# A change to a kernel

A Trainium2 kernel in raw Bass. Each change is traced through the code before it is run; then its result is given, and at the end why.

## The inputs

From the reference program:

~~~python
D_MODEL = 1024
BATCH = 1
SEQ = 512
DEPTH = 1
CTX_LEN = 256
GRID_W = 64
N_SUBLAYERS = 3
D_FF = 2816
FFN_HALF = 0.5
GLA_HEADS = 4
GLA_DK = 64
GLA_DV = 128
GLA_GATE_RANK = 16
GLA_GATE_NORMALIZER = 16.0
HGRN_HEADS = 4
HGRN_DK = 128
HGRN_DV = 128
GLA_QK = GLA_HEADS * GLA_DK
GLA_V = GLA_HEADS * GLA_DV
HGRN_K = HGRN_HEADS * HGRN_DK
HGRN_V = HGRN_HEADS * HGRN_DV
MIX_WIDTH = GLA_V + HGRN_V
IN_SPLITS = (GLA_QK, GLA_QK, GLA_V, GLA_V, GLA_GATE_RANK, GLA_GATE_RANK, HGRN_K, HGRN_K, HGRN_K, HGRN_V, HGRN_V)
IN_WIDTH = sum(IN_SPLITS)
CHUNK = 32
LN_EPS = 1e-5
NORM_EPS = 1e-6
POS_THETA = 10000.0
DN_ALPHA = (2.0 * DEPTH) ** 0.25
DN_BETA = (8.0 * DEPTH) ** -0.25
kernel_name = "hybrid_gla_hgrn2_dit_layer"
_drawn_inputs = setup_inputs
def setup_inputs(seed: int = 0) -> dict:
    key = jax.random.key(seed)
    ks = jax.random.split(key, 24)
    f32 = jnp.float32
    def w(k, shape, fan_in, scale=1.0):
        return jax.random.normal(k, shape, f32) * (scale * fan_in ** -0.5)
    def noise(k, shape, scale):
        return jax.random.normal(k, shape, f32) * scale
    n_mod = 3 * N_SUBLAYERS
    return {
        "x": jax.random.normal(ks[0], (BATCH, SEQ, D_MODEL), f32),
        "c": jax.random.normal(ks[1], (BATCH, D_MODEL), f32),
        "ctx": jax.random.normal(ks[2], (BATCH, CTX_LEN, D_MODEL), f32),
        "c_ctx": jax.random.normal(ks[3], (D_MODEL,), f32),
        "w_ada": w(ks[4], (DEPTH, D_MODEL, n_mod * D_MODEL), D_MODEL, 0.5),
        "b_ada": noise(ks[5], (DEPTH, n_mod * D_MODEL), 0.02),
        "ln_gain": 1.0 + noise(ks[6], (DEPTH, N_SUBLAYERS, D_MODEL), 0.05),
        "ln_bias": noise(ks[7], (DEPTH, N_SUBLAYERS, D_MODEL), 0.02),
        "ffn1_w_in": w(ks[8], (DEPTH, D_MODEL, 2 * D_FF), D_MODEL),
        "ffn1_w_out": w(ks[9], (DEPTH, D_FF, D_MODEL), D_FF, DN_BETA),
        "w_mix_in": w(ks[10], (DEPTH, D_MODEL, IN_WIDTH), D_MODEL),
        "gla_a2_fwd": w(ks[11], (DEPTH, GLA_GATE_RANK, GLA_QK), GLA_GATE_RANK),
        "gla_a2_bwd": w(ks[12], (DEPTH, GLA_GATE_RANK, GLA_QK), GLA_GATE_RANK),
        "gla_a_bias_fwd": noise(ks[13], (DEPTH, GLA_QK), 0.1),
        "gla_a_bias_bwd": noise(ks[14], (DEPTH, GLA_QK), 0.1),
        "hgrn_lb_logits": noise(ks[15], (2, DEPTH + 1, HGRN_K), 0.1),
        "gla_norm_gain": 1.0 + noise(ks[16], (DEPTH, GLA_DV), 0.05),
        "hgrn_norm_gain": 1.0 + noise(ks[17], (DEPTH, HGRN_DV), 0.05),
        "w_mix_out": w(ks[18], (DEPTH, MIX_WIDTH, D_MODEL), MIX_WIDTH, DN_BETA),
        "ffn2_w_in": w(ks[19], (DEPTH, D_MODEL, 2 * D_FF), D_MODEL),
        "ffn2_w_out": w(ks[20], (DEPTH, D_FF, D_MODEL), D_FF, DN_BETA),
    }
def setup_inputs(seed=0):
    import zlib
    import numpy as np
    out = dict(_drawn_inputs(seed))
    spreads = {}
    factors = {'ctx': 7.275,
     'c_ctx': 8.0,
     'b_ada': 5.222,
     'gla_a2_fwd': 3.587,
     'gla_a_bias_fwd': 8.0,
     'gla_a_bias_bwd': 8.0,
     'hgrn_lb_logits': 8.0,
     'gla_norm_gain': 8.0,
     'hgrn_norm_gain': 8.0}
    for name, (base, spread) in spreads.items():
        noise = np.random.default_rng([zlib.crc32(name.encode()), seed]).standard_normal(out[name].shape)
        drawn = base * np.exp(spread * noise) if base else spread * noise
        out[name] = jnp.asarray(drawn.astype(out[name].dtype))
    for name, factor in factors.items():
        out[name] = (out[name] * factor).astype(out[name].dtype)
    return out
~~~

## The kernel

This version passes the check below. Parts that the changes do not touch are left out, as marked.

~~~python
from contextlib import ExitStack
import concourse.bass as bass
from concourse import mybir
F32 = mybir.dt.float32
F32R = mybir.dt.float32r
I32 = mybir.dt.int32
ALU = mybir.AluOpType
ACT = mybir.ActivationFunctionType
P = 128
D = 1024
KT = D // P
FF = 2816
# ... lines 13 to 16 left out
CHUNK = 32
CPT = P // CHUNK
# ... lines 19 to 24 left out
R_BADA, R_GBIAS, R_LB, R_GAIN, R_C = 0, 72, 76, 92, 94
N_ROWS = 110
SLOT = 8 * 256
ADA_FIRST, ADA_BLOCKS, ADA_SLOTS = 8, 36, 6
ADA_SEQ = [0, 4, 1, 5, 2, 6, 3, 7] + list(range(8, ADA_BLOCKS))
# ... lines 30 to 47 left out
    jobs.extend(("V", v, ab) for v in range(2) for ab in range(2))
    jobs.append(("LR",))
    for g, (kind, _) in enumerate(GROUPS):
        jobs.extend(("mix", g, name) for name in (("q", "gate0", "k", "gate1") if kind == "G" else
                                                  ("q", "f0", "gate0", "f1")))
    jobs.extend(("early", ks) for ks in range(2))
    jobs.extend((("mo", 1, 0), ("mo", 0, 1), ("mo", 1, 1)))
    ffn("L2")
    return jobs
JOBS = weight_jobs()
JOB = {key: i for i, key in enumerate(JOBS)}
def last_out_job(key):
    tag, part, half, _ = key
    return JOB["mo", half, 1] if tag == "M" else JOB[tag, "out", part, half, len(OUT_STEPS[FFN_PARTS[tag][part]]) - 1]
L2_FIRST = JOB["L2", "in", 0, 0]
def slot_of(i):
# ... lines 64 to 69 stand in the diff
def counted(keys):
    return {key: i for i, key in enumerate(keys)}
def out_keys(tag):
    tiles = TC if tag == "C" else TL
    return [(tag, part, half, i) for part in range(len(FFN_PARTS[tag])) for half in range(2) for i in range(tiles)]
MERGED_ORDER = [(0, 0), (0, 1), (1, 0), (1, 1), (0, 2), (1, 2), (0, 3), (1, 3)]
Y = counted(out_keys("L1") + out_keys("C") + [("M", 0, half, i) for half, i in MERGED_ORDER] + out_keys("L2"))
LAST_TILE = {"L1": TL - 1, "C": TC - 1, "M": TL - 1, "L2": TL - 1}
YS = counted([key for key in Y if key[3] != LAST_TILE[key[0]]])
HID = counted([(tag, part, j) for tag in ("L1", "C", "L2") for part, n in enumerate(FFN_PARTS[tag]) for j in range(n)])
PRE = counted([("ctx", 0, i) for i in range(TC)] + [("lat", 1, i) for i in range(TL)]
              + [("ctx", 1, i) for i in range(TC)] + [("lat", 2, i) for i in range(TL)])
POST = counted([("lat", 0, i) for i in range(TL)] + [("ctx", 0, i) for i in range(TC)]
               + [("lat", s, i) for s in (1, 2) for i in range(TL)])
STAT = counted([("pre", "lat", 0, i) for i in range(TL)] + [("pre", "ctx", 0, i) for i in range(TC)]
               + [("post", "lat", 0, i) for i in range(TL)] + [("pre", "lat", 1, i) for i in range(TL)]
# ... lines 86 to 107 left out
def build(nc, t, out):
    with ExitStack() as ctx:
        def sb(name, shape, dt=F32, where=ctx):
            return where.enter_context(nc.sbuf_tensor(name, shape, dt))
        def sem(name):
            return ctx.enter_context(nc.semaphore(name))
# ... lines 114 to 118 left out
        ones = sb("ones", [P, P])
        cols = sb("cols", [P, N_ROWS])
        mods = sb("mods", [P, 72, 2])
        scale1 = sb("scale1", [P, KT, 2])
# ... lines 123 to 125 left out
        c_cols = sb("c_cols", [P, KT, CHUNK])
        quad_sum = sb("quad_sum", [P, 2])
# ... lines 128 to 136 left out
        a2 = [sb(f"a2_{d}", [32, 256]) for d in range(2)]
        dn = [sb(f"dn{d}", [P, NH]) for d in range(2)]
        fq = [sb(f"fq{d}", [P, NH]) for d in range(2)]
        fu = [sb(f"fu{d}", [P, NH]) for d in range(2)]
        em = [sb(f"em{d}", [P, 1]) for d in range(2)]
        dec = [sb(f"dec{d}", [P, TL]) for d in range(2)]
        sb("w_offset", [P, 120])
        with ExitStack() as s0:
            w_raw = [sb(f"w_raw{s}", [P, SLOT], F32, s0) for s in range(2)]
            w_hi = [sb(f"w_hi{s}", [P, SLOT], F32R, s0) for s in range(2)]
            w_lo = [sb(f"w_lo{s}", [P, SLOT], F32R, s0) for s in range(2)]
            gain_bias_b = sb("gain_bias_b", [P, 2, D], F32, s0)
            gate_b = sb("gate_b", [P, D], F32, s0)
            xn = sb("xn", [P, D], F32, s0)
            hfull0 = sb("hfull", [P, KT, P], F32, s0)
            with ExitStack() as s3:
# ... lines 153 to 159 stand in the diff
                    prow = sb("prow", [8, W], F32, s1)
                    pcol = sb("pcol", [P, W], F32, s1)
                    tri = sb("tri", [P, 2, P], F32, s1)
# ... lines 163 to 168 stand in the diff
                    between_h = [sb(f"h_full{i}", [P, KT, P], F32, s1) for i in range(1, TL)]
                    between_xn = sb("xn_other", [P, D], F32, s1)
                    between_sq = sb("x_squares", [P, D], F32, s1)
                with ExitStack() as s1:
                    hid_last = [sb(f"hid_{x}_last", [P, 11, W], F32R, s1) for x in ("hi", "lo")]
            with ExitStack() as s3:
                w_hi.append(sb("w_hi2", [P, SLOT], F32R, s3))
                sb("glu_place", [P, 2, W], F32, s3)
                w_lo.append(sb("w_lo2", [P, SLOT], F32R, s3))
        gain_b, bias_b = gain_bias_b[:, 0, :], gain_bias_b[:, 1, :]
        for block in (xc, gain_bias_b):
            ada_slots.append(block[:, :, :].rearrange("p a (b c) -> p (a b) c", c=256))
        sums = small[:, 0:3 * TL].rearrange("p (a b) -> p a b", b=3)
        mod_k = hfull0[:, :, :].rearrange("p (a b) c -> p a (b c)", a=2)
        first_row = glu[:, 0, :]
        first_xn = xn[:, :], hfull0[:, :, :].rearrange("p a b -> p (a b)")
# ... lines 185 to 194 left out
            Q = [beside[5][:, i * SEQ:(i + 1) * SEQ] for i in range(2)]
            def per_direction(d):
                return (sb(f"tail{d}", [P, TOK], F32, s2), sb(f"tail_u{d}", [P, 3 * P], F32, s2),
                        sb(f"kinv{d}", [P, SEQ], F32, s2), sb(f"qdec{d}", [P, SEQ], F32, s2),
                        sb(f"qstate{d}", [P, SEQ], F32, s2))
            set0 = per_direction(0)
            attT = [sb(f"attT{d}", [P, TL, P], F32, s2) for d in range(2)]
            ktok = sb("ktok", [P, 5, P], F32, s2)
            St = sb("state", [P, TL, P], F32, s2)
            sb("unused", [P, 256], F32, s2)
            mT = sb("mT", [P, KT, SEQ], F32, s2)
            vtok = sb("vtok", [P, TT, D], F32, s2)
            set1 = per_direction(1)
            gates = [sb(f"gate{i}", [P, SEQ], F32, s2) for i in range(4)]
            lr = sb("lr", [32, TOK], F32, s2)
            SQ = sb("squares", [P, SEQ], F32, s2)
# ... lines 211 to 218 stand in the diff
        def x_of(what, i):
            return xl[:, i, :] if what == "lat" else xc[:, i, :]
        def stat_col(what, i):
            return i if what == "lat" else TL + i
        def is_last(q):
            return q >= PRE["lat", 2, 0]
        def h_full(q):
            i = q - PRE["lat", 2, 0]
            return (between_h[i - 1] if i > 0 else hfull0)[:, :, :]
        def x_norm(q):
            return (between_xn if is_last(q) and (q - PRE["lat", 2, 0]) % 2 else xn)[:, :]
        def hidden_bank(tag, part, j):
            return 6 if (tag, part, j) == ("L2", 0, 2) else 2 * (j % 2)
        def turn_banks(q):
            if is_last(q):
                return (0, 1) if q == PRE["lat", 2, 1] else (4, 5)
            return (5, 6) if q < PRE["ctx", 1, 0] else (6, 7)
        def ada_slot(m):
            return ada_slots[m % ADA_SLOTS if m < ADA_FIRST else 0]
# ... lines 238 to 287 left out
        s_pcol = sem("position_columns_loaded")
        s_ones = sem("ones_loaded")
        s_spread = sem("row_spreader_ready")
        s_posps = sem("position_rows_spread")
        s_fxn = sem("first_tokens_normalized")
        s_fturned = sem("first_tokens_turned")
        s_xnT = sem("first_turned_tokens_taken")
        s_fada = sem("first_ada_products_done")
        s_frow = sem("first_ada_rows_taken")
        s_fpair = sem("first_ada_pair_turned")
        s_fout = sem("first_ada_pair_evacuated")
        s_hk = sem("first_h_tile_ready")
        s_loaded = [sem(f"slot{s}_loaded") for s in range(2)]
        s_hi = [sem(f"slot{s}_hi_ready") for s in range(3)]
        s_lo = [sem(f"slot{s}_lo_ready") for s in range(3)]
        s_done = [sem(f"slot{s}_products_done") for s in range(3)]
# ... lines 304 to 312 stand in the diff
        s_silu_c = sem("silu_c_ready")
        s_lbe = sem("lb_exp_ready")
        s_own = sem("vector_chain")
        s_scale = sem("scale_ready")
        s_stat = sem("stats_ready")
        s_std = sem("std_ready")
        s_xn = sem("xn_ready")
        s_turned = sem("x_turned")
        s_mod = sem("modulated")
        s_hhi = sem("h_hi_ready")
        s_fmod = sem("first_h_tile_modulated")
        s_lbd = sem("lb_differences_ready")
        s_fhi = sem("first_h_tile_hi_ready")
        s_h = sem("h_ready")
        s_gb = sem("gain_bias_loaded")
        s_gate_ps = sem("gate_rows_made")
# ... lines 329 to 412 left out
        def _(sp):
            def load(i):
# ... lines 415 to 420 left out
                if key[1:2] == ("in",):
# ... lines 422 to 425 left out
                    for u in range(2):
                        sp.dma_start(dst[:, :, u, :], src[:, :, u * FF + c0:u * FF + c0 + P]).then_inc(s_loaded[s], 16)
                        if (i, u) == (1, 0):
                            sp.dma_start(ones[:, :], t["k_ones"]).then_inc(s_ones, 16)
# ... lines 430 to 464 left out
            for m in range(ADA_SLOTS):
                sp.wait_ge(s_ada_first[m], 32 if m + ADA_SLOTS < ADA_FIRST else 16)
# ... lines 467 to 488 left out
        def _(pool):
            def ada(m):
                if m > ADA_FIRST:
                    pool.wait_ge(s_ada_done, m - ADA_FIRST)
                elif m >= ADA_SLOTS:
                    pool.wait_ge(s_fada, m + 1 - ADA_SLOTS if m < ADA_FIRST else ADA_FIRST)
                b = ADA_SEQ[m]
                pool.dma_start(ada_slot(m)[:, :, :], wad[:, :, b * 256:(b + 1) * 256]
                               ).then_inc(s_ada_first[m % ADA_SLOTS] if m < ADA_FIRST else s_ada_loaded, 16)
            def positions(i):
                pool.wait_ge(s_x[i], 16)
                pool.wait_ge(s_pcol, 16)
                nc.gpsimd.tensor_tensor(xl[:, i, W:D], xl[:, i, W:D], pcol[:, :], ALU.add).then_inc(s_pos, 1)
            nc.gpsimd.memset(c_cols[:, :, :], 0.0).then_inc(s_czero, 1)
# ... lines 503 to 505 left out
            pool.wait_ge(s_ones, 16)
            for m in range(ADA_SLOTS):
                ada(m)
# ... lines 509 to 514 left out
            for m in range(ADA_SLOTS, ADA_FIRST):
                ada(m)
# ... lines 517 to 520 left out
            nc.gpsimd.memset(smask[:, CHUNK::HALF], 1.0).then_inc(s_zero, 1)
            for m in range(ADA_FIRST, ADA_BLOCKS):
                ada(m)
# ... lines 524 to 531 left out
            def plus_one(g, name):
# ... lines 533 to 535 left out
                nc.gpsimd.tensor_scalar(buf, buf, BIG, 1.0, ALU.min, ALU.add).then_inc(s_sc, 1)
            def state_queries(g, d):
# ... lines 538 to 541 left out
                nc.gpsimd.tensor_tensor(QST[d][:, :].rearrange("p (n c) -> p n c", c=HALF),
                                        QDEC[d][:, :].rearrange("p (n c) -> p n c", c=HALF),
                                        fq[d][:, :].unsqueeze(2).to_broadcast([P, NH, HALF]), ALU.mult
# ... lines 545 to 561 left out
        def _(act):
# ... lines 563 to 575 left out
            def std_of(what, stream, s, a, b):
                act.wait_ge(s_stat, STAT[what, stream, s, b - 1] + 1)
                c = stat_col(stream, 0)
                nc.scalar.activation(std[:, c + a:c + b], mv[:, c + a:c + b, 1], ACT.Sqrt, bias=eps_ln[:, :]
                                     ).then_inc(s_std, 1)
            def centred_std(what, s, i):
                act.wait_ge(s_stat, STAT[what, "lat", s, i] + 1)
                nc.scalar.activation(between_sq[:, :], xl[:, i, :], ACT.Square, bias=mv[:, i, 0:1], scale=-1.0,
                                     accum_out=mv[:, i, 1:2]).then_inc(s_sum, 1)
                act.wait_ge(s_sum, STAT[what, "lat", s, i] - STAT["post", "lat", 1, 0] + 1)
                nc.scalar.activation(std[:, i:i + 1], mv[:, i, 1:2], ACT.Sqrt, bias=eps_ln[:, :], scale=1.0 / D
                                     ).then_inc(s_std, 1)
            def modulate(q):
# ... lines 589 to 596 left out
                for k in range(KT):
                    ins = nc.scalar.activation(h_full(q)[:, k, :], ps[:, turn_banks(q)[k // 4], (k % 4) * P:(k % 4 + 1) * P],
                                               ACT.Identity, bias=mods[:, (3 * s + 1) * KT + k, v:v + 1],
                                               scale=scale1[:, k, v:v + 1])
# ... lines 601 to 660 left out
            nc.scalar.activation(c_cols[:, :, 0:2].rearrange("p k v -> p v k"),
                                 cols[:, R_C:R_C + 16].rearrange("p (v k) -> p v k", v=2), ACT.Silu
                                 ).then_inc(s_silu_c, 1)
# ... lines 664 to 681 left out
            for pair in range(4):
                act.wait_ge(s_scale, pair + 1)
                for k in (2 * pair, 2 * pair + 1):
                    if k >= 2:
                        act.wait_ge(s_hk, k - 1)
                    nc.scalar.activation(mod_k[:, k % 2, :], xnT[:, k, :], ACT.Identity, bias=mods[:, KT + k, 0:1],
                                         scale=scale1[:, k, 0:1]).then_inc(s_fmod, 1)
# ... lines 689 to 737 left out
            def gla_abs(g, d):
                act.wait_ge(s_z, Z[g, d] + 1)
                act.wait_ge(s_ld, n2(g, d) - 1)
                bias = cols[:, R_GBIAS + 2 * d + g:R_GBIAS + 2 * d + g + 1]
                nc.scalar.activation(X0[:, CTX:TOK], ps[:, 0, :], ACT.Abs, bias=bias)
                nc.scalar.activation(X0[:, 0:CTX], ps[:, 1, 0:CTX], ACT.Abs, bias=bias).then_inc(s_abs, 1)
            def gla_log(g, d):
# ... lines 745 to 747 left out
                nc.scalar.activation(X0, X0, ACT.Ln, bias=1.0).then_inc(s_lz, 1)
            def decays(g, d):
# ... lines 750 to 758 left out
                mid = (CHUNK - 1) if d == 0 else (SEQ - CHUNK)
# ... lines 760 to 774 left out
            def inverse_rms(g):
                for hd, _, _ in heads_of(g):
                    act.wait_ge(s_ms, hd + 1)
                    nc.scalar.activation(squares_of(hd), ps[:, ms_bank(g, hd), :], ACT.Ln, bias=eps_rms[:, :],
# ... lines 779 to 913 left out
                std_of("post", "lat", 2, i, i + 1)
        @block.vector
        def _(dve):
            own = [0]
            def link(ins):
                own[0] += 1
                ins.then_inc(s_own, 1)
                dve.wait_ge(s_own, own[0])
            def wait_done(i):
                dve.wait_ge(s_done[slot_of(i)], USES[i] + 1)
            def split_lo(i):
                if i >= len(JOBS):
                    return
                s, n = slot_of(i), USES[i]
                raw, hi, lo = weights(i)
                dve.wait_ge(s_hi[s], n + 1)
# ... lines 930 to 943 stand in the diff
                    ins = nc.vector.bn_stats(stats[:, 6 * h:6 * h + 6], x[:, h * W:(h + 1) * W])
                link(ins)
                nc.vector.bn_aggr(mv[:, c, :], stats[:, :]).then_inc(s_stat, 1)
                dve.wait_ge(s_stat, STAT[what, stream, s, i] + 1)
            def half_statistics(i, h):
                dve.wait_ge(s_yev, Y["L2", 1, h, i] + 1)
                ins = nc.vector.bn_stats(last_stats[:, i, 6 * h:6 * h + 6], xl[:, i, h * W:(h + 1) * W])
                if h:
                    link(ins)
                    nc.vector.bn_aggr(mv[:, i, :], last_stats[:, i, :]).then_inc(s_stat, 1)
                    dve.wait_ge(s_stat, STAT["post", "lat", 2, i] + 1)
            def reciprocal_std(what, stream, s, i):
                c = stat_col(stream, i)
                dve.wait_ge(s_std, STD[what, stream, s, i])
                link(nc.vector.reciprocal(rstd[:, c:c + 1], std[:, c:c + 1]))
            def normalize(stream, s, i):
# ... lines 960 to 965 left out
                nc.vector.tensor_scalar(x_norm(q), x, mv[:, c, 0:1], rstd[:, c:c + 1], ALU.subtract, ALU.mult
# ... lines 967 to 971 left out
            def post_center(stream, s, i):
                c, x = stat_col(stream, i), x_of(stream, i)
                dve.wait_ge(s_gb, 32 * (s + 1))
                link(nc.vector.scalar_tensor_tensor(out=x, in0=x, scalar=mv[:, c, 0:1], in1=gain_b[:, :],
                                                    op0=ALU.subtract, op1=ALU.mult))
            def post_scale(stream, s, i):
                c, x = stat_col(stream, i), x_of(stream, i)
                reciprocal_std("post", stream, s, i)
                nc.vector.scalar_tensor_tensor(out=x, in0=x, scalar=rstd[:, c:c + 1], in1=bias_b[:, :],
                                               op0=ALU.mult, op1=ALU.add).then_inc(s_xnew, 1)
                dve.wait_ge(s_xnew, POST[stream, s, i] + 1)
            def add_output(key, gate):
# ... lines 984 to 991 left out
                link(nc.vector.tensor_tensor(bank, bank, gate_b[:, half * W:(half + 1) * W], ALU.mult))
                if tag == "M":
                    ins = nc.vector.scalar_tensor_tensor(out=x, in0=x, scalar=ALPHA, in1=bank, op0=ALU.mult, op1=ALU.add,
                                                         accum_out=sums[:, i, half:half + 1])
                elif part == 0:
                    ins = nc.vector.scalar_tensor_tensor(out=x, in0=x, scalar=ALPHA, in1=bank, op0=ALU.mult, op1=ALU.add)
                else:
                    ins = nc.vector.tensor_tensor(x, x, bank, ALU.add)
                ins.then_inc(s_yev, 1)
            def post_mean(i):
                dve.wait_ge(s_yev, Y["M", 0, 1, i] + 1)
                nc.vector.tensor_scalar(mv[:, i, 0:1], sums[:, i, 0:1], sums[:, i, 1:2], 1.0 / D, ALU.add, ALU.mult
                                        ).then_inc(s_stat, 1)
            def post_norm(i):
                reciprocal_std("post", "lat", 1, i)
                post_center("lat", 1, i)
                nc.vector.scalar_tensor_tensor(out=xl[:, i, :], in0=xl[:, i, :], scalar=rstd[:, i:i + 1], in1=bias_b[:, :],
                                               op0=ALU.mult, op1=ALU.add, accum_out=sums[:, i, 2:3]).then_inc(s_xnew, 1)
                dve.wait_ge(s_xnew, POST["lat", 1, i] + 1)
                nc.vector.tensor_scalar(mv[:, i, 0:1], sums[:, i, 2:3], 1.0 / D, None, ALU.mult).then_inc(s_stat, 1)
# ... lines 1012 to 1018 stand in the diff
                hid_hi, hid_lo = hidden_of(tag)
                tiles_out = TC if tag == "C" else TL
                b = 0
# ... lines 1022 to 1029 stand in the diff
                        dve.wait_ge(s_silu, idx + 1)
                        hf = glu[:, j % 2, 0:n]
                        nc.vector.tensor_tensor(hf, ps[:, hidden_bank(tag, part, j) + 1, 0:n], hf, ALU.mult).then_inc(s_hf, 1)
                        dve.wait_ge(s_hidhi, idx + 1)
# ... lines 1034 to 1048 stand in the diff
                                    if (tag, part, half) == ("L2", 1, 0):
                                        half_statistics(tile, 0)
                                    if (tag, part, half) == ("L2", 1, 1):
                                        half_statistics(tile, 1)
                                        post_center("lat", 2, tile)
# ... lines 1054 to 1061 stand in the diff
                    if b == 3:
                        dve.wait_ge(s_ctx, 32)
                        for i in range(TC):
                            statistics("pre", "ctx", 0, i)
                    if b == 4:
                        normalize("ctx", 0, 0)
                    if b == 5:
                        low_part(PRE["ctx", 0, 0])
                        normalize("ctx", 0, 1)
                    if b == 6:
                        low_part(PRE["ctx", 0, 1])
                if tag == "C":
                    if 1 <= b <= 4:
                        if b == 1:
                            dve.wait_ge(s_yev, Y["L1", 1, 1, TL - 1] + 1)
                        statistics("post", "lat", 0, b - 1)
# ... lines 1078 to 1089 left out
            nc.vector.tensor_copy(spread.rearrange("p (a b) -> p a b", b=64),
                                  ident[0:8, 0:8].unsqueeze(2).to_broadcast([8, 8, 64])).then_inc(s_spread, 1)
            def first_statistics(i):
                dve.wait_ge(s_x[i], 16)
                dve.wait_ge(s_posps, i + 1)
                link(nc.vector.tensor_tensor(xl[:, i, 0:W], ps[:, i, :], xl[:, i, 0:W], ALU.add))
                dve.wait_ge(s_pos, i + 1)
                statistics("pre", "lat", 0, i)
            def first_normalize(i):
# ... lines 1099 to 1101 left out
                nc.vector.tensor_scalar(first_xn[i % 2], xl[:, i, :], mv[:, i, 0:1], rstd[:, i:i + 1], ALU.subtract, ALU.mult
                                        ).then_inc(s_fxn, 1)
            def first_modulation(pair):
# ... lines 1105 to 1111 left out
                dst = mods[:, 0:16, :].rearrange("p (u b j) v -> p u b j v", u=2, b=4)[:, :, pair, :, :]
                bias = cols[:, 0:16].rearrange("p (u b j) -> p u b j", u=2, b=4)[:, :, pair, :]
                nc.vector.tensor_tensor(dst, first_ada_ps, bias.unsqueeze(3).to_broadcast([P, 2, 2, 2]), ALU.add
                                        ).then_inc(s_fout, 1)
                dve.wait_ge(s_fout, pair + 1)
                nc.vector.tensor_scalar(scale1[:, 2 * pair:2 * pair + 2, :], mods[:, 2 * pair:2 * pair + 2, :], 1.0, None,
                                        ALU.add).then_inc(s_scale, 1)
# ... lines 1119 to 1124 left out
            nc.vector.tensor_copy(cols[:, :], cols_ps).then_inc(s_cols, 1)
# ... lines 1126 to 1131 left out
            link(nc.vector.tensor_tensor(quad_sum[:, :], ident[:, 0:2], ident[:, CHUNK:CHUNK + 2], ALU.add))
            link(nc.vector.tensor_tensor(quad_sum[:, :], quad_sum[:, :], ident[:, 2 * CHUNK:2 * CHUNK + 2], ALU.add))
            nc.vector.tensor_tensor(quad_sum[:, :], quad_sum[:, :], ident[:, 3 * CHUNK:3 * CHUNK + 2],
                                    ALU.add).then_inc(s_quad, 1)
# ... lines 1136 to 1142 left out
            lg = cols[:, R_LB:R_LB + 16].rearrange("p (d l h) -> p d l h", d=2, l=2)
# ... lines 1144 to 1148 left out
            dve.wait_ge(s_ones, 16)
            for d in range(2):
                src, dst = (ident[:, :], tri[:, d, :]) if d == 0 else (ident[:, ::-1], tri[:, d, ::-1])
                ins = nc.vector.tensor_tensor_scan(dst, ones[:, :], src, 0.0, ALU.mult, ALU.add)
# ... lines 1153 to 1155 left out
            link(nc.vector.tensor_tensor(lb1[:, :, :], ex[:, :, 0, :], ex[:, :, 1, :], ALU.add))
            link(nc.vector.reciprocal(lb1[:, :, :], lb1[:, :, :]))
            link(nc.vector.tensor_tensor(lb[:, :, :], ex[:, :, 0, :], lb1[:, :, :], ALU.mult))
            link(nc.vector.tensor_scalar(lb1[:, :, :], lb[:, :, :], -1.0, 1.0, ALU.mult, ALU.add))
# ... lines 1160 to 1175 left out
            def forget_plus_one(g, d):
                dve.wait_ge(s_e, FG[g, d] + 1)
                nc.vector.tensor_scalar(X0, X0, BIG, 1.0, ALU.min, ALU.add).then_inc(s_e1, 1)
            def forget(g, d):
                n = GROUPS[g][1]
                dve.wait_ge(s_sig, FG[g, d] + 1)
                nc.vector.tensor_scalar(X0, X0, lb1[:, d, n:n + 1], lb[:, d, n:n + 1], ALU.mult, ALU.add).then_inc(s_f, 1)
                dve.wait_ge(s_f, FG[g, d] + 1)
                dve.wait_ge(s_tail, n2(g, d) - 1)
                nc.vector.tensor_scalar(K, X0, -1.0, 1.0, ALU.mult, ALU.add).then_inc(s_kf, 1)
            def gla_min(g, d):
                dve.wait_ge(s_abs, Z[g, d] + 1)
                dve.wait_ge(s_tail, n2(g, d) - 1)
                bias = cols[:, R_GBIAS + 2 * d + g:R_GBIAS + 2 * d + g + 1]
                nc.vector.tensor_scalar(EX[:, CTX:TOK], ps[:, 0, :], bias, 0.0, ALU.add, ALU.min)
                nc.vector.tensor_scalar(EX[:, 0:CTX], ps[:, 1, 0:CTX], bias, 0.0, ALU.add, ALU.min).then_inc(s_zm, 1)
# ... lines 1192 to 1196 left out
            def scans(g, d):
# ... lines 1198 to 1204 left out
                nc.vector.tensor_tensor_scan(bx, smask[:, :], lx, 0.0, ALU.mult, ALU.add)
                one = ones[:, 0:1].to_broadcast([P, CTX - 1])
                src, dst = (L[:, 1:CTX][:, ::-1], CS[0][:, 0:CTX - 1][:, ::-1]) if d == 0 else (L[:, 0:CTX - 1], CS[1][:, 1:CTX])
                nc.vector.tensor_tensor_scan(dst, one, src, 0.0, ALU.mult, ALU.add).then_inc(s_scan, 1)
                dve.wait_ge(s_scan, n2(g, d))
                b3, c3 = (x.rearrange("p (n c) -> p n c", c=HALF) for x in (B, C))
                mid, edge = (CHUNK - 1, HALF - 1) if d == 0 else (CHUNK, 0)
                nc.vector.tensor_tensor(c3, b3, b3[:, :, mid:mid + 1].to_broadcast([P, NH, HALF]), ALU.subtract
# ... lines 1213 to 1215 left out
                link(nc.vector.tensor_tensor(dn[d][:, here], c3[:, here, edge], b3[:, there, mid], ALU.add))
                dve.wait_ge(s_tail, n2(g, d) - 1)
                nc.vector.tensor_tensor(EX[:, CTX:TOK].rearrange("p (n c) -> p n c", c=HALF),
                                        dn[d][:, :].unsqueeze(2).to_broadcast([P, NH, HALF]), c3, ALU.subtract
                                        ).then_inc(s_df, 1)
            def decayed(g, d):
                dve.wait_ge(s_q, g + 1)
                dve.wait_ge(s_eq, n2(g, d))
                nc.vector.tensor_tensor(QDEC[d][:, :], Q[g % 2], QDEC[d][:, :], ALU.mult).then_inc(s_qdec, 1)
# ... lines 1225 to 1229 left out
                nc.vector.tensor_tensor(KINV[d][:, :], K[:, CTX:TOK], KINV[d][:, :], ALU.mult).then_inc(s_kinv, 1)
            def tails(g, d):
                dve.wait_ge(s_ex, n2(g, d))
                nc.vector.tensor_tensor(TAIL[d][:, :], K, EX, ALU.mult).then_inc(s_tail, 1)
                dve.wait_ge(s_fac, n2(g, d))
                nc.vector.tensor_tensor(dec[d][:, :], fq[d][:, second_half(d)], fu[d][:, first_half(d)], ALU.mult
# ... lines 1236 to 1238 left out
                nc.vector.tensor_tensor(TAILU[d][:, :].rearrange("p (n c) -> p n c", c=HALF),
                                        TAILX[d][:, a * HALF:(a + 6) * HALF].rearrange("p (n c) -> p n c", c=HALF),
                                        fu[d][:, a:a + 6].unsqueeze(2).to_broadcast([P, 6, HALF]), ALU.mult
                                        ).then_inc(s_tailu, 1)
            def mask(g, d, hd):
# ... lines 1244 to 1251 left out
                nc.vector.copy_predicated(attT[d][:, :, :], amask[:, d, :].unsqueeze(1).to_broadcast([P, TL, P]),
                                          ps[:, att_bank(g, hd), :].rearrange("p (a b) -> p a b", b=P)).then_inc(s_am, 1)
            def states(g, d):
# ... lines 1255 to 1257 left out
                for step in range(TL):
                    u = ps[:, 5, step * P:(step + 1) * P]
                    if step == 0:
                        ins = nc.vector.tensor_scalar(St[:, 0, :], u, em[d][:, 0:1], None, ALU.mult)
                    else:
                        tile = order(d)[step - 1]
                        ins = nc.vector.scalar_tensor_tensor(out=St[:, step, :], in0=St[:, step - 1, :],
                                                             scalar=dec[d][:, tile:tile + 1], in1=u,
                                                             op0=ALU.mult, op1=ALU.add)
# ... lines 1267 to 1269 left out
            def merged(g):
                gcol = R_GAIN if GROUPS[g][0] == "G" else R_GAIN + 1
                for hd, _, _ in heads_of(g):
                    dve.wait_ge(s_rinv, hd + 1)
                    sq = mT[:, KT - 1, :] if hd in (1, 3) else SQ[:, :]
                    nc.vector.scalar_tensor_tensor(out=mT[:, hd, :], in0=ps[:, o_bank(g, hd), :],
                                                   scalar=cols[:, gcol:gcol + 1], in1=sq, op0=ALU.mult, op1=ALU.mult
# ... lines 1277 to 1279 left out
                    nc.vector.tensor_tensor(mT[:, hd, :], mT[:, hd, :], gates[hd % 4][:, :], ALU.mult).then_inc(s_m, 1)
            def hgrn_q(g):
                dve.wait_ge(s_ss, SILU[g, "q"] + 1)
                nc.vector.scalar_tensor_tensor(out=Q[g % 2], in0=Q[g % 2], scalar=128.0 ** -0.5, in1=ps[:, 2, :],
                                               op0=ALU.mult, op1=ALU.mult).then_inc(s_q, 1)
            def head_gate(g, name):
                buf = silu_buffer(g, name)
                dve.wait_ge(s_ss, SILU[g, name] + 1)
                nc.vector.tensor_tensor(buf, buf, ps[:, 2, :], ALU.mult).then_inc(s_gv, 1)
# ... lines 1289 to 1409 left out
            normalize("lat", 2, 3)
            low_part(PRE["lat", 2, 2])
            low_part(PRE["lat", 2, 3])
            ffn("L2", ("lat", 2))
        @block.tensor
        def _(pe):
            def product(dst, s_high, s_low, m_high, m_low, start, stop):
                nc.tensor.matmul(dst, s_low, m_high, start=start, stop=False)
                nc.tensor.matmul(dst, s_high, m_low, start=False, stop=False)
                return nc.tensor.matmul(dst, s_high, m_high, start=False, stop=stop)
            def ready(i):
                pe.wait_ge(s_lo[slot_of(i)], USES[i] + 1)
            def project(i, width, c, m, cells, k0=0, k1=KT):
                hi, lo = (x.rearrange("p (k c) -> p k c", c=width) for x in weights(i)[1:])
                for bank, a, n, off in cells:
                    for k in range(k0, k1):
# ... lines 1426 to 1447 stand in the diff
                if q and q != PRE["lat", 2, 1]:
                    pe.wait_ge(s_mod, q)
                for k in range(KT):
                    ins = nc.tensor.transpose(ps[:, turn_banks(q)[k // 4], (k % 4) * P:(k % 4 + 1) * P],
                                              x_norm(q)[:, k * P:(k + 1) * P], ident[:, :])
                ins.then_inc(s_turned, 1)
            def gate_rows(n, blocks):
                s, v = ((0, 0), (0, 1), (1, 0), (2, 0))[n]
                pe.wait_ge(s_ada_out, blocks - ADA_FIRST)
                b = (5, 5, 4, 6)[n]
                for k in range(KT):
                    column = mods[:, (3 * s + 2) * KT + k, v:v + 1].to_broadcast([P, P])
                    ins = nc.tensor.matmul(ps[:, b + k // 4, (k % 4) * P:(k % 4 + 1) * P], column, ident[:, :],
                                           start=True, stop=True)
                ins.then_inc(s_gate_ps, 1)
            def hidden_free(tag, part, j):
                idx = HID[tag, part, j]
                if (tag, part) == ("L2", 0) and j <= 2:
                    pe.wait_ge(s_hf, idx - j)
                    pe.wait_ge(s_yev, Y[(("M", 0, 0, 1), ("M", 0, 0, 3), ("M", 0, 1, 3))[j]] + 1)
                    return
                if j >= 2:
                    pe.wait_ge(s_hf, idx - 1)
                    return
                pe.wait_ge(s_hf, idx - j)
                pe.wait_ge(s_yev, Y[tag, part, 0, 0] if j else max(Y[tag, part, 0, 0] - TL, 0))
            def hidden(tag, part, j, a, n, last=True):
                i = JOB[tag, "in", part, j]
                c0 = tokens_of(tag)[0]
                ready(i)
# ... lines 1478 to 1485 stand in the diff
                    ins.then_inc(s_done[slot_of(i)], 1)
            def out_half(tag, part, half, b):
                tiles = FFN_PARTS[tag][part]
                hid_hi, hid_lo = hidden_of(tag)
                base = HID[tag, part, 0]
                steps = len(OUT_STEPS[tiles])
                n_tiles = TC if tag == "C" else TL
                for s in range(steps):
                    i = JOB[tag, "out", part, half, s]
                    k0, kk = out_k(tag, part, s)
                    hi, lo = (x.rearrange("p (k c) -> p k c", c=W) for x in weights(i)[1:])
                    ready(i)
                    for tile in range(n_tiles):
                        if s == 0:
                            if half == 0:
                                pe.wait_ge(s_hf, base + (tiles if y_bank((tag, part, 0, tile)) in
                                                         (2 * ((tiles - 1) % 2), 2 * ((tiles - 1) % 2) + 1) else tiles - 1))
                            else:
                                pe.wait_ge(s_hf, base + tiles)
                                if tag != "C":
                                    pe.wait_ge(s_yev, Y[tag, part, 1, 0] - (3 if tile == 3 else 4))
                                    if tag == "L1" and part == 0 and tile == 0:
                                        pe.wait_ge(s_gate, 1)
                                    if tag == "L2" and part == 0 and tile == 2:
                                        pe.wait_ge(s_gate, 4)
                        for k in range(kk):
                            pe.wait_ge(s_hid, base + k0 + k + 1)
                            c = slice(tile * P, (tile + 1) * P)
                            ins = product(ps[:, y_bank((tag, part, half, tile)), :], hid_hi[:, k0 + k, c],
                                          hid_lo[:, k0 + k, c], hi[:, k, :], lo[:, k, :],
                                          k0 + k == 0, k0 + k == tiles - 1)
                        if tile == n_tiles - 1:
# ... lines 1518 to 1525 stand in the diff
                    b += 1
                return b
            def last_half():
                part, half = 1, 1
                tiles = FFN_PARTS["L2"][part]
                base = HID["L2", part, 0]
                hid_hi, hid_lo = hid_last
                pe.wait_ge(s_hid, base + tiles)
                for s, tile in LAST_ORDER:
                    i = JOB["L2", "out", part, half, s]
                    k0, kk = out_k("L2", part, s)
                    hi, lo = (x.rearrange("p (k c) -> p k c", c=W) for x in weights(i)[1:])
                    ready(i)
                    if s == 0:
                        pe.wait_ge(s_yev, Y["L2", part, 1, 0] - (3 if tile == 3 else 4))
# ... lines 1541 to 1578 left out
            def first_ada(m):
# ... lines 1580 to 1582 left out
                for k in range(KT):
                    q0 = (k % CPT) * CHUNK
                    ins = nc.tensor.matmul(first_row_ps[m % 2][q0:q0 + CHUNK, :], c_cols[:, k, :], ada_slot(m)[:, k, :],
                                           start=k < CPT, stop=k >= KT - CPT)
                ins.then_inc(s_fada, 1)
            def first_pair_turn(pair):
# ... lines 1589 to 1592 left out
                for u in range(2):
                    for j in range(2):
                        c = 256 * u + j * P
                        ins = nc.tensor.matmul(first_ada_ps[:, u, j, :], first_row[:, c:c + P], quad_sum[:, :],
# ... lines 1597 to 1628 left out
            pe.wait_ge(s_silu_c, 1)
# ... lines 1630 to 1805 left out
            def mean_squares(g):
                for hd, _, _ in heads_of(g):
# ... lines 1808 to 1811 left out
                    nc.tensor.matmul(ps[:, ms_bank(g, hd), :], ones[:, :], sq, start=True, stop=True).then_inc(s_ms, 1)
# ... lines 1813 to 1934 left out
def constants():
    import numpy as np
    j, i = np.meshgrid(np.arange(P), np.arange(P), indexing="ij")
    same = j // CHUNK == i // CHUNK
    prow, pcol = position_rows()
    starts = np.where(np.arange(TOK) % CHUNK == 0, 0.0, 1.0)
    return {
        "k_ident": np.eye(P, dtype=np.float32),
        "k_ones": np.ones((P, P), np.float32),
        "k_cmask": (j[:, 0:1] // CHUNK == np.arange(CPT)[None, :]).astype(np.float32),
# ... lines 1945 to 1969 left out
~~~

## The check

Each version is built for the chip and then run in the instruction-level simulator with its race detector on. The run must end, and the outputs must be finite and agree with the reference within bounds. A version can fail by a data race, a semaphore race, a deadlock, NaN or inf, wrong values, a read of memory that it has not written, or a refusal by the build. The simulator fills memory that was never written with NaN and refuses most reads of bytes that still belong to an earlier tile.

## Change 1, to the kernel above

~~~diff
--- before.py
+++ after.py
@@ -64,6 +64,8 @@
     return i % 2 if i < L2_FIRST else (2, L2_FIRST % 2, (L2_FIRST + 1) % 2)[(i - L2_FIRST) % 3]
 USES = [sum(slot_of(j) == slot_of(i) for j in range(i)) for i in range(len(JOBS))]
 L1_JOBS = [i for i, key in enumerate(JOBS) if key[0] == "L1"]
+def vectors_of(m):
+    return 2 if m < 20 else 1
 def ada_of(i):
     m = ADA_FIRST + i - 2
     return m if i in L1_JOBS and ADA_FIRST <= m < ADA_BLOCKS else None
@@ -153,7 +155,6 @@
                 xc = sb("xc", [P, TC, D], F32, s3)
                 glu = sb("glu", [P, 2, W], F32, s3)
                 ada_block = sb("ada_block", [P, KT, 256], F32, s3)
-                ada_row = sb("ada_row", [P, 256], F32, s3)
                 with ExitStack() as s1:
                     ada_slots = [ada_block] + [sb(f"ada_block{i}", [P, KT, 256], F32, s1) for i in range(1, 4)]
                     rows = sb("rows", [P, P], F32, s1)
@@ -163,6 +164,7 @@
                     xnT = sb("xnT", [P, KT, SEQ], F32, s1)
                 with ExitStack() as s1:
                     hid_lat = [sb(f"hid_{x}_lat", [P, 11, W], F32R, s1) for x in ("hi", "lo")]
+                    ada_sum = sb("ada_sum", [P, 2, 256], F32, s1)
                 with ExitStack() as s1:
                     hid_ctx = [sb(f"hid_{x}_ctx", [P, 22, CTX], F32R, s1) for x in ("hi", "lo")]
                 with ExitStack() as s1:
@@ -211,8 +213,7 @@
         TAIL, TAILU, KINV, QDEC, QST = zip(set0, set1)
         TAILX = [TAIL[d][:, CTX:TOK] for d in range(2)]
         ps = ctx.enter_context(nc.psum_tensor("ps", [P, 8, W], F32))
-        ada_row_ps = ps[:, 7, 0:256]
-        ada_ps = ps[:, 7, 256:260].rearrange("p (a b) -> p a b", b=2)
+        ada_ps = ps[:, 7, 256:264].rearrange("p (a b c) -> p a b c", a=2, b=2)
         first_row_ps = [ps[:, b, 0:256] for b in (7, 4)]
         first_ada_ps = ps[:, 5, 0:8].rearrange("p (u a b) -> p u a b", u=2, b=2)
         cols_ps = ps[:, 4, 256:256 + N_ROWS]
@@ -304,9 +305,8 @@
         s_sum = sem("centred_squares_summed")
         s_ada_first = [sem(f"ada_slot{i}_loaded") for i in range(ADA_SLOTS)]
         s_ada_loaded = sem("ada_loaded")
-        s_ada_done = sem("ada_products_done")
+        s_ada_done = sem("ada_sums_ready")
         s_ada_out = sem("ada_evacuated")
-        s_ada_row = sem("ada_rows_taken")
         s_ada_turned = sem("ada_rows_turned")
         s_cols_ps = sem("cols_turned")
         s_cols = sem("cols_ready")
@@ -930,14 +930,29 @@
                 if waits_for_tails(i):
                     dve.wait_ge(s_tailu, n2(len(GROUPS) - 1, 1))
                 nc.vector.tensor_tensor(lo, raw, hi.bitcast(F32), ALU.subtract).then_inc(s_lo[s], 1)
-            def ada_take(m):
-                dve.wait_ge(s_ada_done, m + 1 - ADA_FIRST)
-                nc.vector.tensor_copy(ada_row[:, :], ada_row_ps).then_inc(s_ada_row, 1)
+            def ada_sums(m):
+                dve.wait_ge(s_ada_loaded, 16 * (m - ADA_FIRST + 1))
+                dve.wait_ge(s_silu_c, 1)
+                n = vectors_of(m)
+                for k in range(KT):
+                    for v in range(n):
+                        acc, c = ada_sum[:, v, :], c_cols[:, k, v:v + 1]
+                        if k == 0:
+                            ins = nc.vector.tensor_scalar(acc, ada_block[:, k, :], c, None, ALU.mult)
+                        else:
+                            dve.wait_ge(s_own, own[0] + 1 - n)
+                            ins = nc.vector.scalar_tensor_tensor(out=acc, in0=ada_block[:, k, :], scalar=c, in1=acc,
+                                                                 op0=ALU.mult, op1=ALU.add)
+                        if (k, v) != (KT - 1, n - 1):
+                            own[0] += 1
+                            ins.then_inc(s_own, 1)
+                ins.then_inc(s_ada_done, 1)
             def ada_out(m):
                 dve.wait_ge(s_ada_turned, m + 1 - ADA_FIRST)
-                b = ADA_SEQ[m]
-                bias = cols[:, 2 * b:2 * b + 2].unsqueeze(2).to_broadcast([P, 2, 2])
-                nc.vector.tensor_tensor(mods[:, 2 * b:2 * b + 2, :], ada_ps, bias, ALU.add).then_inc(s_ada_out, 1)
+                b, n = ADA_SEQ[m], vectors_of(m)
+                bias = cols[:, 2 * b:2 * b + 2].unsqueeze(2).to_broadcast([P, 2, n])
+                nc.vector.tensor_tensor(mods[:, 2 * b:2 * b + 2, 0:n], ada_ps[:, :, 0:n, 0], bias, ALU.add
+                                        ).then_inc(s_ada_out, 1)
             def statistics(what, stream, s, i):
                 x, c = x_of(stream, i), stat_col(stream, i)
                 for h in range(2):
@@ -1012,7 +1027,8 @@
             def scale_of(s):
                 dve.wait_ge(s_ada_out, (0, 12, 24)[s])
                 dve.wait_ge(s_mod, (0, PRE["ctx", 0, TC - 1] + 1, PRE["ctx", 1, TC - 1] + 1)[s])
-                nc.vector.tensor_scalar(scale1[:, :, :], mods[:, 24 * s:24 * s + 8, :], 1.0, None,
+                n = 1 if s == 2 else 2
+                nc.vector.tensor_scalar(scale1[:, :, 0:n], mods[:, 24 * s:24 * s + 8, 0:n], 1.0, None,
                                         ALU.add).then_inc(s_scale, 1)
             def ffn(tag, gate):
                 c0, n = tokens_of(tag)
@@ -1022,8 +1038,6 @@
                 for part, tiles in enumerate(FFN_PARTS[tag]):
                     for j in range(tiles):
                         i, idx = JOB[tag, "in", part, j], HID[tag, part, j]
-                        if ada_of(i) is not None:
-                            ada_out(ada_of(i))
                         if i != L2_FIRST:
                             split_lo(i + 2)
                         wait_done(i)
@@ -1034,15 +1048,15 @@
                         nc.vector.tensor_tensor(hid_lo[:, j, :], hf, hid_hi[:, j, :].bitcast(F32), ALU.subtract
                                                 ).then_inc(s_hid, 1)
                         between(tag, b)
+                        if ada_of(i) is not None:
+                            ada_out(ada_of(i))
                         if ada_of(i + 1) is not None:
-                            ada_take(ada_of(i + 1))
+                            ada_sums(ada_of(i + 1))
                         b += 1
                     for half in range(2):
                         steps = len(OUT_STEPS[tiles])
                         for s in range(steps):
                             i = JOB[tag, "out", part, half, s]
-                            if ada_of(i) is not None:
-                                ada_out(ada_of(i))
                             if s == steps - 1:
                                 for tile in range(tiles_out):
                                     add_output((tag, part, half, tile), gate)
@@ -1054,8 +1068,10 @@
                                         post_scale("lat", 2, tile)
                             split_lo(i + 2)
                             between(tag, b)
+                            if ada_of(i) is not None:
+                                ada_out(ada_of(i))
                             if ada_of(i + 1) is not None:
-                                ada_take(ada_of(i + 1))
+                                ada_sums(ada_of(i + 1))
                             b += 1
             def between(tag, b):
                 if tag == "L1":
@@ -1426,22 +1442,15 @@
                         ins = product(ps[0:m, bank, off:off + n], hi[:, k, c:c + m], lo[:, k, c:c + m],
                                       h_hi[:, k, a:a + n], h_lo[:, k, a:a + n], k == 0, k == KT - 1)
                 return ins
-            def ada(m):
-                pe.wait_ge(s_ada_loaded, 16 * (m - ADA_FIRST + 1))
-                if m > ADA_FIRST:
-                    pe.wait_ge(s_ada_out, m - ADA_FIRST)
-                else:
+            def ada_turn(m):
+                pe.wait_ge(s_ada_done, m + 1 - ADA_FIRST)
+                if m == ADA_FIRST:
                     pe.wait_ge(s_frow, ADA_FIRST)
-                for k in range(KT):
-                    q0 = (k % CPT) * CHUNK
-                    ins = nc.tensor.matmul(ada_row_ps[q0:q0 + CHUNK, :], c_cols[:, k, :], ada_slot(m)[:, k, :],
-                                           start=k < CPT, stop=k >= KT - CPT)
-                ins.then_inc(s_ada_done, 1)
-            def ada_turn(m):
-                pe.wait_ge(s_ada_row, m + 1 - ADA_FIRST)
-                for j in range(2):
-                    ins = nc.tensor.matmul(ada_ps[:, j, :], ada_row[:, j * P:(j + 1) * P], quad_sum[:, :],
-                                           start=True, stop=True)
+                    pe.wait_ge(s_ones, 16)
+                for v in range(vectors_of(m)):
+                    for j in range(2):
+                        ins = nc.tensor.matmul(ada_ps[:, j, v, :], ada_sum[:, v, j * P:(j + 1) * P], ones[:, 0:2],
+                                               start=True, stop=True)
                 ins.then_inc(s_ada_turned, 1)
             def turn(q):
                 pe.wait_ge(s_xn, q + 1)
@@ -1478,8 +1487,6 @@
                 hidden_free(tag, part, j)
                 for u in range(2):
                     ins = project(i, 256, u * P, P, [(hidden_bank(tag, part, j) + u, c0 + a, n, a)])
-                    if u == 0 and ada_of(i) is not None:
-                        ada(ada_of(i))
                 if ada_of(i) is not None:
                     ada_turn(ada_of(i))
                 if last:
@@ -1518,8 +1525,6 @@
                             ins.then_inc(s_done[slot_of(i)], 1)
                         elif s == steps - 1:
                             ins.then_inc(s_y, 1)
-                        if tile == 1 and ada_of(i) is not None:
-                            ada(ada_of(i))
                     if ada_of(i) is not None:
                         ada_turn(ada_of(i))
                     between(tag, b)
~~~

### Trace

1. Hunks in order.
- `vectors_of(m)`: 2 for m < 20, else 1.
- Allocation: `ada_row` (1024 B per partition) goes. `ada_sum` [P,2,256] (2048 B) is placed after `hid_lat`.
- PSUM: `ada_row_ps` goes. `ada_ps` is bank 7 columns 256:264, as (2,2,2).
- Semaphores: `s_ada_row` goes. `s_ada_done` is now incremented by Vector.
- `ada_take` becomes `ada_sums`; `ada_out` takes n vectors.
- `scale_of(2)` handles only v=0.
- `ffn` on Vector: `ada_out` moves after `between`, and `ada_sums` replaces `ada_take`.
- Tensor: `ada` goes. `ada_turn` multiplies `ada_sum` by `ones[:, 0:2]`. Both call sites of `ada` are removed.

2. Arithmetic. `ada_sums` forms acc[p, col] = sum over k of block[p,k,col]·c_cols[p,k,v]. `ada_turn` has a stationary operand `ada_sum[:, v, j*P:(j+1)*P]` of [128,128] and a moving operand of [128,2], so the output is [128,2] with each column the sum over partitions. That is the full 1024-long dot product. `ada_ps[:, :, 0:n, 0]` is [P,2,n], matching `mods[:, 2b:2b+2, 0:n]` and the broadcast bias. All matmul operands are fp32 in SBUF, and each output is a closed group with start and stop. Shapes and values agree.

3. Is an unwritten v=1 read later? For m ≥ 8, b = m and block b gives mod columns 2b and 2b+1. Two vectors cover m=8..19, columns 16..39: gate of s=0 (16..23), scale of s=1 (24..31), shift of s=1 (32..39). Columns 40..71 get v=0 only. `gate_rows` uses (0,0),(0,1),(1,0),(2,0), so v=1 is needed only for columns 16..23. `scale_of(1)` reads both vectors of 24..31, and `scale_of(2)` reads 0:1 of 48..55. Context is modulated only for s=0 and 1 by `PRE`. The threshold 20 is exact.

4. Which jobs run it? `ada_of(i)` = 6+i, so m=8..35 maps to i=2..29. L1 has input jobs 0..10, output jobs 11..16, input jobs 17..27 and output jobs 28..33, assuming three steps per half. All 28 blocks fall in L1, the last two in output steps 28 and 29, neither of which is a final step.

5. Vector chain, n=2, m=8, with own = o at entry. (0,0) gives o+1 and (0,1) gives o+2. (1,0) waits for o+2+1-2 = o+1, the completion of (0,0). (1,1) waits for o+2, the completion of (0,1). Middle trip (4,0): own is o+8, and the wait is o+7, which is (3,0). Last trip: (7,0) increments `s_own` to o+15; (7,1) increments only `s_ada_done`. The next `link` expects o+16 and gets it. With n=1 every wait is own[0], the previous product. Only Vector increments `s_own`, in queue order, so no other increment can meet these waits. Each read-after-write has its semaphore.

6. Inputs of the sums. `s_ada_loaded` ≥ 16(m-7): m=8 needs 16, m=35 needs 448. The pool issues block m+1 only after `s_ada_done` ≥ m-7, so only one load is in flight and no mixed count occurs. `c_cols` is guarded by `s_silu_c`. The refill of `ada_block` waits on the last product; the (7,0) read is earlier in a strict FIFO queue, as the Trainium skill's PSUM page states for VectorE. The scalar, block and accumulator all start at partition 0, so the different-quadrant hazard is absent.

7. Does `ada_sums(m+1)` overwrite `ada_sum` while Tensor reads it? Job i calls `ada_out(m)`, with `dve.wait_ge(s_ada_turned, m + 1 - ADA_FIRST)`, before `ada_sums(m+1)`. The increment is on the last matmul, and matmuls complete in order. For m=8, m=20 and m=35 alike the earlier read is finished, and the earlier Vector write is covered by the same wait.

8. Bank 7. The removed `ada` waited on `s_ada_out`. Can `ada_turn(m+1)` now write while Vector reads `ada_ps` for m? `ada_turn(m+1)` needs `s_ada_done` m+2-8, whose increment sits on a Vector instruction queued after `ada_out(m)`; FIFO and at least seven chained waits put the read first. For m=8 the kept `s_frow` wait covers the first-row evacuation, and `s_ones` covers `ones`.

9. Placement. From s3's start: `xc` 8192, `glu` 4096, `ada_block` 8192 = 20480; the inner region now begins there instead of at 21504. The first group is 24576+512+2048+2048+1024+16384 = 46592. `hid_lat` is 45056, so `ada_sum` takes 45056..47104 and overlaps the k=7 part of `xnT` (44544..46592). The first write is at the end of job 1. By then Vector has passed `wait_done(1)`; those products consumed all k of h, hence the scalar reads of `xnT[:, 7]`. `hid_ctx` ends at 45056, clear of it. Peak within this branch: -1024+512, so it shrinks by 512 bytes.

10. The inner groups move down 1024 bytes against the mixer's buffers. From `set0` to `unused` is 10752+4096+2560+2048+1024 = 20480, equal to the between group (12288+4096+4096). The start of s2 is in left-out lines. The new overlap is with mixer operands, and `h_full1` is written only after mix-out outputs, which need every merged head. `hid_last` comes later still. `w_lo2` ends at 20480, so it does not meet `hid_last`. No printed line opens a conflict.

11. Deadlock? Tensor job i's `ada_turn` needs Vector at the end of job i-1, which needs `s_done` or `s_y` of job i-1. For i=14, Vector's job 13 outputs need `s_y`, incremented on matmuls queued before job 14. In `hidden`, `s_done` is on the projection. `low_part` at b=5 needs Tensor's turn, which can follow `ada_turn` of job 5, fed at the end of job 4. No cycle there.

12. `ada_out` now follows `between`. Would a Tensor `gate_rows` wait for it ahead of a turn that Vector's `between` needs? Count 4 arrives at job 5 after `low_part`. Tensor's placement of `gate_rows` stands in left-out lines; its first printed need is the output of part 0, jobs 11 onward. This stays an unclosed but narrow risk.

13. Weighing. No certain fault was found. The riskiest new access is `ada_sums` overwriting `ada_sum`, closed by the `s_ada_turned` wait in `ada_out`. Remaining doubt lies in unseen placement and `gate_rows`. The forecast is that the version passes.

Verdict before the run: it passes the check (chance of passing: 82 in 100).

### Result

The version passed the check. It also gave the right result on a Trainium2 chip.

## Why change 1 passed

A near version read memory that it had not written, or went out of bounds:

~~~text
RuntimeError: Attempt to read data for sbuf tensor mods (id: 13) accessed memory that's partially uninitialized
~~~

From that version to this one:

~~~diff
--- before.py
+++ after.py
@@ -1028,5 +1028,6 @@
                 dve.wait_ge(s_ada_out, (0, 12, 24)[s])
                 dve.wait_ge(s_mod, (0, PRE["ctx", 0, TC - 1] + 1, PRE["ctx", 1, TC - 1] + 1)[s])
-                nc.vector.tensor_scalar(scale1[:, :, :], mods[:, 24 * s:24 * s + 8, :], 1.0, None,
+                n = 1 if s == 2 else 2
+                nc.vector.tensor_scalar(scale1[:, :, 0:n], mods[:, 24 * s:24 * s + 8, 0:n], 1.0, None,
                                         ALU.add).then_inc(s_scale, 1)
             def ffn(tag, gate):
~~~

`ada_out` now writes `mods[:, 2 * b:2 * b + 2, 0:n]`, with `n` from `return 2 if m < 20 else 1`. Blocks 8 to 19 fill both vectors of columns 16 to 39. Blocks 20 to 35 fill only vector 0 of columns 40 to 71, so vector 1 there is never written.

The easiest break was a reader that still took both vectors. `scale_of(2)` reads columns 48 to 55, which blocks 24 to 27 write with n = 1. The near version read `mods[:, 24 * s:24 * s + 8, :]`, and its message names `mods` as partially uninitialized. In this version `n = 1 if s == 2 else 2` limits both the read and the `scale1` write. The message names no instruction, but this is the only line that differs.

`scale_of(1)` reads columns 24 to 31, filled in both vectors after the 12 blocks it waits for. `gate_rows` needs vector 1 only at s = 0, columns 16 to 23. `PRE` holds context tiles for s = 0 and 1 only, so `modulate` needs no context value at s = 2. The kernel before the change wrote both vectors of every block, which made the full slice safe.

The deciding rule is the check's: memory must be written before it is read.

The trace in hindsight. Step 3 decided it: it counted the columns that each vector count fills and matched them with `gate_rows`, `scale_of(1)` and `scale_of(2)`. Step 4 assumed three output steps per half. Step 10 left open where `set0` begins, and step 12 left the place of `gate_rows` open. The clean run settles the deadlock doubt and shows no overlap fault in the simulator. The trace did not ask about (7,0) for n = 2: no printed wait covers its `s_own` increment before the turn, so Tensor relies on Vector finishing in order before (7,1) raises `s_ada_done`.

To carry over. When a change stops computing part of a shared table, list each later reader's slice, including whole-axis slices such as `:`, against the exact columns and vectors still written.
